# A change to a kernel

A Trainium2 kernel in Tile. Each change is traced through the code before it is run; then its result is given, and at the end why.

## The inputs

From the reference program:

~~~python
D_MODEL = 1024
BATCH = 1
SEQ = 512
DEPTH = 2
N_A_LAYERS = DEPTH // 2
N_B_LAYERS = DEPTH - N_A_LAYERS
EPS = 1e-6
PLE_DIM = 256
D_FF = ((8 * D_MODEL // 3 + 255) // 256) * 256
A_KEY_DIM = 128
A_HEADS = D_MODEL // A_KEY_DIM
A_VAL_DIM = D_MODEL // A_HEADS
A_WIDTH = A_HEADS * A_KEY_DIM
A_CHUNK = 64
B_HEADS = 16
B_NOPE = 128
B_ROPE = 64
B_VDIM = 128
B_Q_LORA = 512
B_KV_LORA = 256
Q_BLOCK = 128
ROPE_THETA = 10000.0
kernel_name = 'yoco_hgrn2_mla_macaron_ple'
_drawn_inputs = setup_inputs
def setup_inputs(seed: int = 0) -> dict:
    key = jax.random.key(seed)
    ks = jax.random.split(key, 24)
    f32 = jnp.float32
    def w(k, shape, fan_in):
        return jax.random.normal(k, shape, f32) * (fan_in ** -0.5)
    def gain(k, shape):
        return 1.0 + 0.02 * jax.random.normal(k, shape, f32)
    offset = jax.random.randint(ks[2], (BATCH, 1), 0, 1024, dtype=jnp.int32)
    positions = offset + jnp.arange(SEQ, dtype=jnp.int32)[None, :]
    return {
        'x': jax.random.normal(ks[0], (BATCH, SEQ, D_MODEL), f32),
        'p': jax.random.normal(ks[1], (DEPTH, BATCH, SEQ, PLE_DIM), f32),
        'positions': positions,
        'norm_gains': gain(ks[3], (DEPTH, 4, D_MODEL)),
        'ffn_w_in': w(ks[4], (DEPTH, 2, D_MODEL, 2 * D_FF), D_MODEL),
        'ffn_w_out': w(ks[5], (DEPTH, 2, D_FF, D_MODEL), D_FF),
        'ple_w_gate': w(ks[6], (DEPTH, D_MODEL, D_MODEL), D_MODEL),
        'ple_w_in': w(ks[7], (DEPTH, PLE_DIM, D_MODEL), PLE_DIM),
        'a_w_in': w(ks[8], (N_A_LAYERS, D_MODEL, 4 * A_WIDTH), D_MODEL),
        'a_lb_logits': 0.1 * jax.random.normal(ks[9], (N_A_LAYERS + 1, A_WIDTH), f32),
        'a_out_gain': gain(ks[10], (N_A_LAYERS, A_VAL_DIM)),
        'a_w_out': w(ks[11], (N_A_LAYERS, A_WIDTH, D_MODEL), A_WIDTH),
        'kv_norm_in': gain(ks[12], (D_MODEL,)),
        'kv_w_down': w(ks[13], (D_MODEL, B_KV_LORA + B_ROPE), D_MODEL),
        'kv_latent_norm': gain(ks[14], (B_KV_LORA,)),
        'kv_w_up': w(ks[15], (B_KV_LORA, B_HEADS * (B_NOPE + B_VDIM)), B_KV_LORA),
        'b_w_dq': w(ks[16], (N_B_LAYERS, D_MODEL, B_Q_LORA), D_MODEL),
        'b_q_norm': gain(ks[17], (N_B_LAYERS, B_Q_LORA)),
        'b_w_uq': w(ks[18], (N_B_LAYERS, B_Q_LORA, B_HEADS * (B_NOPE + B_ROPE)), B_Q_LORA),
        'b_w_out': w(ks[19], (N_B_LAYERS, B_HEADS * B_VDIM, D_MODEL), B_HEADS * B_VDIM),
        'final_norm': gain(ks[20], (D_MODEL,)),
    }
def setup_inputs(seed=0):
    import zlib
    import numpy as np
    out = dict(_drawn_inputs(seed))
    spreads = {}
    factors = {'a_out_gain': 5.632,
     'kv_norm_in': 8.0,
     'kv_latent_norm': 8.0,
     'b_q_norm': 8.0,
     'final_norm': 2.949}
    for name, (base, spread) in spreads.items():
        noise = np.random.default_rng([zlib.crc32(name.encode()), seed]).standard_normal(out[name].shape)
        drawn = base * np.exp(spread * noise) if base else spread * noise
        out[name] = __import__('jax').numpy.asarray(drawn.astype(out[name].dtype))
    for name, factor in factors.items():
        out[name] = (out[name] * factor).astype(out[name].dtype)
    return out
~~~

## The kernel

This version passes the check below. Parts that the changes do not touch are left out, as marked.

~~~python
from contextlib import ExitStack
import numpy as np
import concourse.bass as bass
import concourse.tile as tile
from concourse import mybir
from concourse._compat import with_exitstack
F32 = mybir.dt.float32
F32R = mybir.dt.float32r
I32 = mybir.dt.int32
AF = mybir.ActivationFunctionType
ALU = mybir.AluOpType
AX = mybir.AxisListType
P = 128
T = 512
NT = T // P
D = 1024
KC = D // P
DFF = 2816
NF = DFF // P
NH = NF // 2
A_HEADS = 8
B_HEADS = 16
EPS = 1e-6
WB = 8
STEPS = [1, 4, 16]
MASKED = -(2.0 ** 100)
MAGIC = 12582912.0
TWO_PI_1 = 6.28125
TWO_PI_2 = float(np.float32(2.0 * np.pi - 6.28125).view(np.uint32).__and__(np.uint32(0xFFFFF000)).view(np.float32))
TWO_PI_3 = float(np.float32(2.0 * np.pi - 6.28125 - TWO_PI_2))
PI_LOW = float(np.nextafter(np.float32(np.pi), np.float32(0)))
V_GAIN = 0
V_KVIN = 64
V_FIN = 72
V_LAT = 80
V_QN = 82
V_AOUT = 86
V_LB = 87
V_N = 103
C_ID = 0
C_J = 128
C_MASK = 256
C_FREQ = 768
C_SIGN = 769
C_N = 770
@with_exitstack
def kernel_body(
    ctx: ExitStack,
    tc: tile.TileContext,
    xT: bass.AP,
    pT: bass.AP,
    pos: bass.AP,
    wall: bass.AP,
    vec: bass.AP,
    cst: bass.AP,
    msk: bass.AP,
    outT: bass.AP,
):
    nc = tc.nc
    act, dve, pool, pe = nc.scalar, nc.vector, nc.gpsimd, nc.tensor
    cpool = ctx.enter_context(tc.tile_pool(name="cpool", bufs=1))
    wpool = ctx.enter_context(tc.tile_pool(name="wpool", bufs=1))
    spool = ctx.enter_context(tc.tile_pool(name="spool", bufs=1))
    tpool = ctx.enter_context(tc.tile_pool(name="tpool", bufs=1))
    qpool = ctx.enter_context(tc.tile_pool(name="qpool", bufs=1))
    psum = ctx.enter_context(tc.tile_pool(name="psum", bufs=1, space=bass.MemoryType.PSUM))
    count = [0]
    def name(s):
        count[0] += 1
        return f"{s}{count[0]}"
    def slot(s="s", dt=F32, tag="s"):
        return spool.tile([P, T], dt, tag=tag, bufs=BUFS[tag], name=name(s))
    def tiny(n=4):
        return tpool.tile([P, n], F32, tag="t", bufs=40, name=name("t"))
    def mm_bank():
        return psum.tile([P, T], F32, tag="mm", bufs=4, name=name("mm"))
    def aux_bank():
        return psum.tile([P, T], F32, tag="aux", bufs=4, name=name("aux"))
    BUFS = {"s": 38, "v": 9, "r": 14, "o": 8, "p": 6, "b": 4}
    FETCH_OFF = 200
    EV_OFF = 400
    vc = cpool.tile([P, V_N], F32, name="vc")
    cs = cpool.tile([P, C_N], F32, name="cs")
    ident = cs[:, C_ID : C_ID + P]
    mhalf = cpool.tile([P, NT], F32, name="mhalf")
    dve.memset(mhalf, -0.5)
    ones = cpool.tile([P, 1], F32, name="ones")
    dve.memset(ones, 1.0)
    jmat = cs[:, C_J : C_J + P]
    stream = {"n": 0, "tiles": 0, "ready": [], "now": None}
    def soon(n):
        return tc.high_priority(offset=n)
    def fetch(pieces=1):
        i = stream["tiles"]
        stream["tiles"] += 1
        raw = wpool.tile([P, WB * P], F32, tag="raw", bufs=3, name=name("raw"))
        nc.sync.dma_start(raw, wall[i])
        hi = wpool.tile([P, WB * P], F32R, tag="whi", bufs=3, name=name("whi"))
        lo = wpool.tile([P, WB * P], F32R, tag="wlo", bufs=3, name=name("wlo"))
        n = WB * P // pieces
        for p in range(pieces):
            s = slice(p * n, (p + 1) * n)
            act.copy(hi[:, s], raw[:, s])
            dve.tensor_tensor(out=lo[:, s], in0=raw[:, s], in1=hi[:, s].bitcast(F32), op=ALU.subtract)
        stream["ready"].append((hi, lo))
    def block(n=1):
        j = stream["n"] % WB
        if j == 0:
            if not stream["ready"]:
                with soon(FETCH_OFF if stream["tiles"] > 8 else 0):
                    fetch()
            stream["now"] = stream["ready"].pop(0)
        assert j + n <= WB
        stream["n"] += n
        s = slice(j * P, (j + n) * P)
        return tuple(w[:, s] for w in stream["now"])
    def mm3(out, a, b, first, last):
        pe.matmul(out, a[0], b[0], start=first, stop=False)
        pe.matmul(out, a[0], b[1], start=False, stop=False)
        pe.matmul(out, a[1], b[0], start=False, stop=last)
    def chain(rhs):
        ps = mm_bank()
        n = len(rhs)
        for k in range(n):
            mm3(ps, block(), rhs[k], k == 0, k == n - 1)
        return ps
    def split(src, scale=None, tag="s"):
        hi, lo = slot("hi", F32R, tag), slot("lo", F32R, tag)
        if scale is None:
            act.copy(hi, src)
            dve.tensor_tensor(out=lo, in0=src, in1=hi.bitcast(F32), op=ALU.subtract)
        else:
            act.activation(hi, src, AF.Copy, scale=scale)
            dve.scalar_tensor_tensor(
                out=lo, in0=src, scalar=scale, in1=hi.bitcast(F32), op0=ALU.mult, op1=ALU.subtract
            )
        return hi, lo
    class Stats:
        def __init__(self, n):
            self.n, self.acc, self.seen = n, None, 0
        def add(self, src):
            self.seen += 1
            sq = slot("sq", F32, "r")
            act.activation(sq, src, AF.Square)
            if self.acc is None:
                self.acc = sq
            else:
                eng = dve if self.seen == self.n else pool
                eng.tensor_tensor(out=self.acc, in0=self.acc, in1=sq, op=ALU.add)
        def sums(self):
            return column_sums(self.acc)
        def columns(self, sums=None):
            v, r = tiny(), tiny()
            dve.tensor_scalar(
                out=v, in0=self.sums() if sums is None else sums, scalar1=1.0 / (self.n * P), scalar2=EPS, op0=ALU.mult, op1=ALU.add
            )
            pool.tensor_tensor(out=r, in0=v, in1=mhalf, op=ALU.pow)
            return r
    def column_dots(*srcs):
        pt = aux_bank()
        for j in range(NT):
            for i, src in enumerate(srcs):
                pe.matmul(
                    pt[:, j : j + 1], src[:, j * P : (j + 1) * P], ones[:, 0:1],
                    start=i == 0, stop=i == len(srcs) - 1,
                )
        return pt[:, 0:NT]
    def column_sums(src):
        pt = aux_bank()
        for j in range(NT):
            pe.transpose(pt[:, j * P : (j + 1) * P], src[:, j * P : (j + 1) * P], ident)
        r = tiny()
        dve.tensor_reduce(out=r, in_=pt.rearrange("p (j q) -> p j q", j=NT), axis=AX.X, op=ALU.add)
        return r
    def spread(r):
        pb = aux_bank()
        for j in range(NT):
            pe.transpose(pb[:, j * P : (j + 1) * P], r[:, j : j + 1].to_broadcast([P, P]), ident)
        return pb
    def rows(stats, sums=None):
        r = stats.columns(sums)
        pb = spread(r)
        rb = slot("rb", F32, "b")
        act.copy(rb, pb)
        return r, rb
    x = [slot("x") for _ in range(KC)]
    def load(c):
        nc.sync.dma_start(x[c], xT[c * P : (c + 1) * P, :])
    def gain(col, c):
        return vc[:, col + c : col + c + 1]
    def ffn(xg, rb, post, beside=None, primed=()):
        primed = list(primed)
        for half in range(2):
            hidden = []
            for f in range(NH):
                pg, pu = (primed.pop(0) if primed else chain(xg) for _ in range(2))
                g = slot("g", F32, "r")
                dve.tensor_tensor(out=g, in0=pg, in1=rb, op=ALU.mult)
                act.activation(g, g, AF.Silu)
                pool.tensor_tensor(out=g, in0=g, in1=rb, op=ALU.mult)
                dve.tensor_tensor(out=g, in0=pu, in1=g, op=ALU.mult)
                hidden.append(split(g, None, "o" if f < 4 else "v" if f < 8 else "s"))
                if half == 1 and f == 5 and beside is not None:
                    beside()
            for m in range(KC):
                po = chain(hidden)
                dve.scalar_tensor_tensor(
                    out=x[m], in0=po, scalar=0.5, in1=x[m], op0=ALU.mult, op1=ALU.add
                )
                if half == 1:
                    post(m)
    class Next:
        def __init__(self, cols, stats=True):
            self.cols = cols
            self.xg = [[] for _ in cols]
            self.stats = Stats(KC)
        def __call__(self, m):
            for i, col in enumerate(self.cols):
                self.xg[i].append(split(x[m], gain(col, m)))
            self.stats.add(x[m])
    def gcol(layer, i):
        return V_GAIN + (layer * 4 + i) * KC
    def bounds():
        lbt = tpool.tile([P, 6 * A_HEADS], F32, tag="lb", bufs=1, name="lbt")
        lg0 = vc[:, V_LB : V_LB + A_HEADS]
        lg1 = vc[:, V_LB + A_HEADS : V_LB + 2 * A_HEADS]
        part = [lbt[:, i * A_HEADS : (i + 1) * A_HEADS] for i in range(6)]
        dve.tensor_tensor(out=part[0], in0=lg0, in1=lg1, op=ALU.max)
        dve.tensor_tensor(out=part[1], in0=lg0, in1=part[0], op=ALU.subtract)
        dve.tensor_tensor(out=part[2], in0=lg1, in1=part[0], op=ALU.subtract)
        act.activation(lbt[:, 3 * A_HEADS : 5 * A_HEADS], lbt[:, A_HEADS : 3 * A_HEADS], AF.Exp)
        dve.tensor_tensor(out=part[5], in0=part[3], in1=part[4], op=ALU.add)
        dve.reciprocal(part[0], part[5])
        dve.tensor_tensor(out=part[1], in0=part[3], in1=part[0], op=ALU.mult)
        dve.tensor_scalar(out=part[2], in0=part[1], scalar1=-1.0, scalar2=1.0, op0=ALU.mult, op1=ALU.add)
        return part[1], part[2]
    def hgrn(xg, stats, lower, upper, post):
        rt, rb = rows(stats)
        mk = slot("mk", I32)
        nc.scalar.dma_start(mk[:, 0 : 96 * len(STEPS)], msk)
        outs = [None] * A_HEADS
        place = [(0, 0), (1, 0), (2, 0), (1, 384)]
        def values(p):
            w = [block(2) for _ in range(KC)]
            tiles = []
            for i in range(2):
                pv = mm_bank()
                with soon(EV_OFF):
                    hi, lo = slot("vhi", F32R, "v"), slot("vlo", F32R, "v")
                for n in range(2):
                    j = 2 * i + n
                    cols = slice(256 * n, 256 * n + 256)
                    for k in range(KC):
                        xs = tuple(a[:, j * P : (j + 1) * P] for a in xg[k])
                        mm3(pv[:, cols], xs, w[k], k == 0, k == KC - 1)
                    with soon(EV_OFF):
                        act.activation(hi[:, cols], pv[:, cols], AF.Copy, scale=rt[:, j : j + 1])
                        dve.scalar_tensor_tensor(
                            out=lo[:, cols], in0=pv[:, cols], scalar=rt[:, j : j + 1], in1=hi[:, cols].bitcast(F32),
                            op0=ALU.mult, op1=ALU.subtract,
                        )
                tiles.append((hi, lo))
            return [
                [
                    tuple(a[:, 256 * (j % 2) + P * e : 256 * (j % 2) + P * e + P] for a in tiles[j // 2])
                    for j in range(NT)
                ]
                for e in range(2)
            ]
        def keys(h):
            pf = chain(xg)
            pq = chain(xg)
            with soon(EV_OFF):
                f, k, q, run = slot("f"), slot("k"), slot("q"), slot("T")
                dve.tensor_tensor(out=f, in0=pf, in1=rb, op=ALU.mult)
                dve.scalar_tensor_tensor(
                    out=q, in0=pq, scalar=float(P) ** -0.5, in1=rb, op0=ALU.mult, op1=ALU.mult
                )
                act.activation(k, f, AF.Sigmoid, scale=-1.0)
                act.activation(f, f, AF.Sigmoid)
                pool.tensor_scalar(
                    out=f, in0=f, scalar1=upper[:, h : h + 1], scalar2=lower[:, h : h + 1], op0=ALU.mult, op1=ALU.add
                )
                pool.tensor_scalar(out=k, in0=k, scalar1=upper[:, h : h + 1], scalar2=1.0, op0=ALU.mult, op1=ALU.mult)
                decay, at = [], 0
                def room(n, c):
                    nonlocal at
                    at += n
                    return run[:, at - n : at].rearrange("p (b c) -> p b c", c=c)
# ... lines 290 to 307 left out
        def recur(res, f, k, q, decay, v):
# ... lines 309 to 317 left out
            qq = qpool.tile([P, 2 * T], F32, tag="qq", bufs=2, name=name("qq"))
# ... lines 319 to 371 left out
            def double(t, m):
                nb = T // (2 * m)
                qd = q.rearrange("p (b h m) -> p b h m", h=2, m=m)
                kd = k.rearrange("p (b h m) -> p b h m", h=2, m=m)
                dve.tensor_tensor(
                    out=qd[:, :, 1, :], in0=qd[:, :, 1, :], in1=t[:, :, 0:1].to_broadcast([P, nb, m]), op=ALU.mult
                )
                pool.tensor_tensor(
                    out=kd[:, :, 0, :], in0=kd[:, :, 0, :], in1=t[:, :, 1:2].to_broadcast([P, nb, m]), op=ALU.mult
                )
# ... lines 382 to 432 left out
        def gate(h):
            pg = chain(xg)
            with soon(EV_OFF):
                g = slot("g", F32, "s")
                dve.tensor_tensor(out=g, in0=pg, in1=rb, op=ALU.mult)
                act.activation(g, g, AF.Sigmoid)
            return g
        def finish(h, o1, sg):
            dve.scalar_tensor_tensor(
                out=o1, in0=o1, scalar=vc[:, V_AOUT : V_AOUT + 1], in1=sg, op0=ALU.mult, op1=ALU.mult
            )
            outs[h] = split(o1, None, "o")
        def project(half):
            for m in range(KC):
                po = chain(outs[4 * half : 4 * half + 4])
                with soon(EV_OFF):
                    dve.tensor_tensor(out=x[m], in0=po, in1=x[m], op=ALU.add)
                    if half == 1:
                        post(m)
# ... lines 452 to 472 left out
        project(1)
    def embed(layer):
        pp = []
        for c in range(2):
            raw = slot("p", F32, "r")
            nc.scalar.dma_start(raw, pT[layer, c * P : (c + 1) * P, :])
            pp.append(split(raw, None, "p"))
        return pp
    def ple(xg, pp, rb, post, n=KC):
        emb = []
        for m in range(KC):
            ps = chain(pp)
            e = slot("e", F32, "o")
            act.copy(e, ps)
            emb.append(e)
        for m in range(n):
            pg = chain(xg)
            g = slot("g", F32, "s")
            dve.tensor_tensor(out=g, in0=pg, in1=rb, op=ALU.mult)
            act.activation(g, g, AF.Sigmoid)
            dve.tensor_tensor(out=g, in0=g, in1=emb[m], op=ALU.mult)
            dve.tensor_tensor(out=x[m], in0=x[m], in1=g, op=ALU.add)
            post(m)
        return emb
    def last(xg, pp, rb):
        scaled, stats, halves = [], Stats(KC - 1), []
        def post(m):
            stats.add(x[m])
            o = slot("xf")
            act.activation(o, x[m], AF.Copy, scale=gain(V_FIN, m))
            scaled.append(o)
        m = KC - 1
        emb = ple(xg, pp, rb, post, m)
        w = [block() for _ in range(KC)]
        half = T // 2
        for h in range(2):
            s = slice(h * half, (h + 1) * half)
            pg = mm_bank()
            for k in range(KC):
                mm3(pg[:, 0:half], w[k], tuple(a[:, s] for a in xg[k]), k == 0, k == KC - 1)
            g = slot("g", F32, "v")[:, 0:half]
            dve.tensor_tensor(out=g, in0=pg[:, 0:half], in1=rb[:, s], op=ALU.mult)
            act.activation(g, g, AF.Sigmoid)
            dve.tensor_tensor(out=g, in0=g, in1=emb[m][:, s], op=ALU.mult)
            dve.tensor_tensor(out=g, in0=x[m][:, s], in1=g, op=ALU.add)
            sq = slot("sq", F32, "r")[:, 0:half]
            act.activation(sq, g, AF.Square)
            sums = aux_bank()
            js = range(h * NT // 2, (h + 1) * NT // 2)
            for j in js:
                c = slice(j * P, (j + 1) * P)
                pe.matmul(sums[:, j : j + 1], stats.acc[:, c], ones, start=True, stop=False)
                pe.matmul(sums[:, j : j + 1], sq[:, c.start - s.start : c.stop - s.start], ones, start=False, stop=True)
            v, q = tiny(2), tiny(2)
            act.activation(v, sums[:, js[0] : js[-1] + 1], AF.Copy, scale=1.0 / D, bias=EPS)
            pool.tensor_tensor(out=q, in0=v, in1=mhalf[:, 0:2], op=ALU.pow)
            r = aux_bank()[:, 0:half]
            for n in range(2):
                pe.transpose(r[:, n * P : (n + 1) * P], q[:, n : n + 1].to_broadcast([P, P]), ident)
            halves.append((s, g, r))
        for s, g, r in halves:
            view = outT[:, s].rearrange("(i c p) t -> i p c t", c=2, p=P)
            for i in range(KC // 2):
                o = slot("o").rearrange("p (c t) -> p c t", c=2)
                for c in range(2):
                    n = 2 * i + c
                    if n == m:
                        dve.scalar_tensor_tensor(
                            out=o[:, c], in0=g, scalar=gain(V_FIN, m), in1=r, op0=ALU.mult, op1=ALU.mult
                        )
                    else:
                        dve.tensor_tensor(out=o[:, c], in0=scaled[n][:, s], in1=r, op=ALU.mult)
                nc.sync.dma_start(view[i], o)
    def rotary():
        pi_ = slot("pos", I32, "r")
        nc.scalar.dma_start(pi_, pos.to_broadcast([P, T]))
        pf = slot("posf", F32, "r")
        dve.tensor_copy(pf, pi_)
        ang = slot("ang", F32, "r")
        dve.tensor_scalar(
            out=ang, in0=pf, scalar1=cs[:, C_FREQ : C_FREQ + 1], scalar2=None, op0=ALU.mult
        )
        def nearest(src, unit):
            t, k = slot("t", F32, "r"), slot("k", F32, "r")
            dve.tensor_scalar(out=t, in0=src, scalar1=1.0 / unit, scalar2=MAGIC, op0=ALU.mult, op1=ALU.add)
            dve.tensor_scalar(out=k, in0=t, scalar1=-MAGIC, scalar2=unit, op0=ALU.add, op1=ALU.mult)
            return k
        kt = slot("kt", F32, "r")
        dve.tensor_scalar(out=kt, in0=ang, scalar1=1.0 / (2.0 * np.pi), scalar2=None, op0=ALU.mult)
        kn = nearest(kt, 1.0)
        kh = nearest(kn, 2048.0)
        kl = slot("kl", F32, "r")
        dve.tensor_tensor(out=kl, in0=kn, in1=kh, op=ALU.subtract)
        r = ang
        for c in (TWO_PI_1, TWO_PI_2, TWO_PI_3):
            for kk in (kh, kl):
                new = slot("r", F32, "r")
                dve.scalar_tensor_tensor(out=new, in0=kk, scalar=-c, in1=r, op0=ALU.mult, op1=ALU.add)
                r = new
        rc = slot("rc", F32, "r")
        dve.tensor_scalar(out=rc, in0=r, scalar1=PI_LOW, scalar2=-PI_LOW, op0=ALU.min, op1=ALU.max)
        ra, rq = slot("ra", F32, "r"), slot("rq", F32, "r")
        dve.scalar_tensor_tensor(out=ra, in0=rc, scalar=-1.0, in1=rc, op0=ALU.mult, op1=ALU.max)
        dve.tensor_scalar(
            out=rq, in0=ra, scalar1=-1.0, scalar2=float(np.float32(np.pi / 2)), op0=ALU.mult, op1=ALU.add
        )
        sin, cos = slot("sin", F32, "p"), slot("cos", F32, "p")
        act.activation(sin, rc, AF.Sin)
        act.activation(cos, rq, AF.Sin)
        return sin, cos
    class Shared:
        def __init__(self):
            self.banks = [aux_bank() for _ in range(3)]
            self.xk = {}
        def take(self, c):
            self.xk[c] = split(x[c], gain(V_KVIN, c))
        def add(self, c):
            xk = self.xk.pop(c)
            for m in range(3):
                mm3(self.banks[m], block(), xk, c == 0, c == KC - 1)
        def finish(self, rb):
            self.st = Stats(2)
            self.lat = []
            for m in range(2):
                c = slot("c")
                dve.tensor_tensor(out=c, in0=self.banks[m], in1=rb, op=ALU.mult)
                self.st.add(c)
                self.lat.append(c)
            self.kr = slot("kr")
            dve.tensor_tensor(out=self.kr, in0=self.banks[2], in1=rb, op=ALU.mult)
    def shared(sh, sin, cos):
        st, lat, kr = sh.st, sh.lat, sh.kr
        tab = slot("tab")
        pool.tensor_scalar(out=tab[0:64, :], in0=cos[0:64, :], scalar1=1.0, scalar2=1.0, op0=ALU.mult, op1=ALU.mult)
        pool.tensor_scalar(
            out=tab[64:128, :], in0=sin[64:128, :], scalar1=cs[64:128, C_SIGN : C_SIGN + 1], scalar2=1.0,
            op0=ALU.mult, op1=ALU.mult,
        )
        kt = slot("kt")
        dve.tensor_tensor(out=kt, in0=kr, in1=tab, op=ALU.mult)
        pj = aux_bank()
        pe.matmul(pj, jmat, kt, start=True, stop=True)
        krope = split(pj)
        _, rc = rows(st)
        cn = []
        for m in range(2):
            c = slot("cn")
            dve.scalar_tensor_tensor(
                out=c, in0=lat[m], scalar=gain(V_LAT, m), in1=rc, op0=ALU.mult, op1=ALU.mult
            )
            cn.append(split(c))
        return cn, krope
    def mla(xg, stats, cn, krope, sin, cos, post):
        _, rb = rows(stats)
        st = Stats(4)
        cq = []
        for m in range(4):
            ps = chain(xg)
            c = slot("cq")
            dve.tensor_tensor(out=c, in0=ps, in1=rb, op=ALU.mult)
            st.add(c)
            cq.append(split(c, gain(V_QN, m)))
        rq = st.columns()
        sc = tiny()
        dve.tensor_scalar(out=sc, in0=rq, scalar1=float(192.0 ** -0.5), scalar2=None, op0=ALU.mult)
        def rope(group):
            pa, pb = chain(cq), chain(cq)
            qa, qb, ta, tb = (slot("rt", F32, "p") for _ in range(4))
            act.copy(qa, pa)
            act.copy(qb, pb)
            dve.tensor_tensor(out=ta, in0=qa, in1=cos, op=ALU.mult)
            pool.tensor_tensor(out=tb, in0=qb, in1=sin, op=ALU.mult)
            dve.tensor_tensor(out=ta, in0=ta, in1=tb, op=ALU.subtract)
            h1, l1 = split(ta, None, "b")
            dve.tensor_tensor(out=qb, in0=qb, in1=cos, op=ALU.mult)
            pool.tensor_tensor(out=qa, in0=qa, in1=sin, op=ALU.mult)
            dve.tensor_tensor(out=qb, in0=qb, in1=qa, op=ALU.add)
            h2, l2 = split(qb, None, "b")
            res = []
            for j in range(4):
                d = slot("qr", F32R)
                s = slice(32 * j, 32 * j + 32)
                for i, src in enumerate((h1, h2, l1, l2)):
                    nc.sync.dma_start(d[32 * i : 32 * i + 32, :].bitcast(F32), src[s, :].bitcast(F32))
                res.append(d)
            return res
        def values(p):
            w = [block(2) for _ in range(2)]
            tiles = []
            for i in range(2):
                pv = mm_bank()
                for n in range(2):
                    j = 2 * i + n
                    for k in range(2):
                        ck = tuple(a[:, j * P : (j + 1) * P] for a in cn[k])
                        mm3(pv[:, 256 * n : 256 * n + 256], ck, w[k], k == 0, k == 1)
                tiles.append(split(pv, None, "v"))
            return [
                [
                    tuple(a[:, 256 * (j % 2) + P * e : 256 * (j % 2) + P * e + P] for a in tiles[j // 2])
                    for j in range(NT)
                ]
                for e in range(2)
            ]
        def scores(qr):
            pk = chain(cn)
            kk = split(pk)
            pq = chain(cq)
            qq = split(pq)
            pt = [slot("P", F32, "r") for _ in range(3)]
            where = [(1, 384), (2, 0), (1, 0), (0, 0)]
            den = tiny()
            res = []
            for i in range(NT):
                w = (i + 1) * P
                qs = slice(i * P, w)
                ps = aux_bank()
                s = ps[:, 0:w]
                mm3(s, (qq[0][:, qs], qq[1][:, qs]), (kk[0][:, 0:w], kk[1][:, 0:w]), True, False)
                pe.matmul(s, qr[:, qs], krope[0][:, 0:w], start=False, stop=False)
                pe.matmul(s, qr[:, qs], krope[1][:, 0:w], start=False, stop=True)
                b, o = where[i]
                p = pt[b][:, o : o + w]
                mx, nb = tiny(1), tiny(1)
                dve.tensor_tensor_reduce(
                    out=p, in0=s, in1=cs[:, C_MASK + T - w : C_MASK + T], scale=1.0, scalar=-3.0e38,
                    op0=ALU.add, op1=ALU.max, accum_out=mx,
                )
                dve.tensor_scalar(
                    out=nb, in0=mx, scalar1=sc[:, i : i + 1], scalar2=-1.0, op0=ALU.mult, op1=ALU.mult
                )
                act.activation(p, p, AF.Exp, bias=nb, scale=sc[:, i : i + 1], accum_out=den[:, i : i + 1])
                rl = tiny(1)
                dve.reciprocal(rl, den[:, i : i + 1])
                pool.tensor_scalar(out=p, in0=p, scalar1=rl, scalar2=1.0, op0=ALU.mult, op1=ALU.mult)
                res.append(p)
            return res
        def weigh(prob, v):
            place = [(0, 0), (1, 0), (2, 0), (1, 384)]
            banks = [aux_bank() for _ in range(3)]
            for i in range(NT):
                for j in range(i + 1):
                    b, o = place[j]
                    o += (i - j) * P
                    pe.transpose(banks[b][:, o : o + P], prob[i][:, j * P : (j + 1) * P], ident)
            at = []
            for b, w in ((0, 512), (1, 512), (2, 256)):
                hi, lo = slot("ph", F32R, "r"), slot("pl", F32R, "r")
                act.copy(hi[:, 0:w], banks[b][:, 0:w])
                dve.tensor_tensor(
                    out=lo[:, 0:w], in0=banks[b][:, 0:w], in1=hi[:, 0:w].bitcast(F32), op=ALU.subtract
# ... lines 724 to 731 left out
        outs = []
        def project(n, part):
            pair = outs[2 * n : 2 * n + 2]
            for m in range(part * KC // 2, (part + 1) * KC // 2):
                po = chain(pair[::-1] if n < B_HEADS // 2 - 1 else pair)
                dve.tensor_tensor(out=x[m], in0=po, in1=x[m], op=ALU.add)
                if n == B_HEADS // 2 - 1:
                    post(m)
        qr, vals = rope(0), values(0)
        last = None
        for h in range(B_HEADS):
            ahead = h < B_HEADS - 1
            rotated, value = qr[h % 4], vals[h % 2]
            if h % 4 == 3 and ahead:
                qr = rope(h // 4 + 1)
            if h % 2 == 1 and ahead:
                vals = values(h // 2 + 1)
            pr = scores(rotated)
            if last is not None:
                outs.append(weigh(*last))
            last = (pr, value)
# ... lines 753 to 755 left out
        outs.append(weigh(*last))
        for part in range(2):
            project(B_HEADS // 2 - 1, part)
    first = Next([gcol(0, 0)])
    primed, heads = [mm_bank() for _ in range(4)], []
    def prime(c, *ks):
        for k in ks:
            w = tuple(a[:, k * P : (k + 1) * P] for a in heads[c])
            mm3(primed[c], w, first.xg[0][k], k == 0, k == KC - 1)
    def head(pieces=1):
        fetch(pieces)
        heads.append(stream["ready"].pop(0))
        stream["n"] += WB
    with tc.manual_schedule(engines={mybir.EngineType.SP, mybir.EngineType.PE}):
        nc.sync.dma_start(vc, vec)
        load(0)
        first(0)
        head(4)
        prime(0, 0)
        for m in range(1, KC):
            load(m)
            first(m)
            if m == 2:
                head(2)
                prime(0, 1, 2)
                prime(1, 0, 1, 2)
            if m == 4:
                head(2)
                for c in range(2):
                    prime(c, 3, 4)
                prime(2, *range(5))
            if m == 5:
                nc.sync.dma_start(cs, cst)
            if m > 4:
                for c in range(3):
                    if m < KC - 1:
                        prime(c, m)
        sums = first.stats.sums()
        for c in range(3):
            prime(c, KC - 1)
        head()
        rb = rows(first.stats, sums)[1]
        prime(3, *range(KC))
    tables, held = [], []
    n1 = Next([gcol(0, 1)])
    def prepare():
        tables.extend(rotary())
        tables.extend(bounds())
    ffn(first.xg[0], rb, n1, prepare, primed)
    sin, cos, lower, upper = tables
    n2 = Next([gcol(0, 2)])
    hgrn(n1.xg[0], n1.stats, lower, upper, n2)
    n3 = Next([gcol(0, 3)])
    ffn(n2.xg[0], rows(n2.stats)[1], n3, lambda: held.append(embed(0)))
    n4 = Next([gcol(1, 0)])
    rb = rows(n3.stats)[1]
    sh = Shared()
    def both(m):
        n4(m)
        sh.take(m)
        if m > 0:
            sh.add(m - 1)
    ple(n3.xg[0], held[0], rb, both)
    sh.add(KC - 1)
    rb = rows(n4.stats)[1]
    sh.finish(rb)
    cn, krope = shared(sh, sin, cos)
    n5 = Next([gcol(1, 1)])
    ffn(n4.xg[0], rb, n5)
    n6 = Next([gcol(1, 2)])
    mla(n5.xg[0], n5.stats, cn, krope, sin, cos, n6)
    n7 = Next([gcol(1, 3)])
    ffn(n6.xg[0], rows(n6.stats)[1], n7, lambda: held.append(embed(1)))
    last(n7.xg[0], held[1], rows(n7.stats)[1])
def _blocks(w):
    k, m = w.shape
    return w.reshape(k // P, P, m // P, P).transpose(2, 0, 1, 3).reshape(-1, P, P)
def _rows(w):
    k, m = w.shape
    return w.reshape(k // P, P, m // P, P).transpose(0, 2, 1, 3).reshape(-1, P, P)
def _stream(i):
    out = []
    def ffn(l, n):
        wi = i["ffn_w_in"][l, n]
        wo = i["ffn_w_out"][l, n]
        for half in range(2):
            for f in range(half * NH, half * NH + NH):
                out.append(_blocks(wi[:, f * P : (f + 1) * P]))
                out.append(_blocks(wi[:, DFF + f * P : DFF + (f + 1) * P]))
            out.append(_blocks(wo[half * NH * P : (half + 1) * NH * P]))
    def ple(l, beside=None):
        out.append(_blocks(i["ple_w_in"][l]))
        for m in range(KC):
            out.append(_blocks(i["ple_w_gate"][l][:, m * P : (m + 1) * P]))
            if beside is not None and m > 0:
                out.append(_blocks(beside[(m - 1) * P : m * P]))
        if beside is not None:
            out.append(_blocks(beside[(KC - 1) * P :]))
    ffn(0, 0)
    wa = i["a_w_in"][0]
    wq, wf, wi, wg = (wa[:, n * D : (n + 1) * D] for n in range(4))
    wo = i["a_w_out"][0]
    def head(w, h, n=1):
        return w[:, h * P : (h + n) * P]
    pairs = A_HEADS // 2
    for p in range(-1, pairs):
        if p < pairs - 1:
            out.append(_rows(head(wi, 2 * p + 2, 2)))
            for h in (2 * p + 2, 2 * p + 3):
                out.append(_blocks(head(wf, h)))
                out.append(_blocks(head(wq, h)))
        if p > 0:
            out.extend(_blocks(head(wg, 2 * p - 2 + e)) for e in range(2))
        if p == pairs - 1:
            out.extend(_blocks(head(wg, 2 * p + e)) for e in range(2))
    out.append(_blocks(wo[: 4 * P]))
    out.append(_blocks(wo[4 * P :]))
    ffn(0, 1)
    wd = i["kv_w_down"]
    x1, x2 = wd[:, 256:288], wd[:, 288:320]
    ple(0, np.concatenate([wd[:, :256], x1, x2, x2, x1], axis=1))
    ffn(1, 0)
    out.append(_blocks(i["b_w_dq"][0]))
    wq = i["b_w_uq"][0].reshape(512, B_HEADS, 192)
    wk = i["kv_w_up"].reshape(256, B_HEADS, 256)
    wo = i["b_w_out"][0]
    def turned(g):
        g = slice(4 * g, 4 * g + 4)
        out.append(_blocks(wq[:, g, 128:160].reshape(512, P)))
        out.append(_blocks(wq[:, g, 160:192].reshape(512, P)))
    def valued(p):
        out.append(_rows(wk[:, 2 * p : 2 * p + 2, 128:].reshape(256, 2 * P)))
    turned(0)
    valued(0)
    def project(n, part):
        a, b, c = 2 * n * P, (2 * n + 1) * P, (2 * n + 2) * P
        rows = [wo[a:b], wo[b:c]]
        if n < B_HEADS // 2 - 1:
            rows = rows[::-1]
        out.append(_blocks(np.concatenate(rows, axis=0)[:, part * D // 2 : (part + 1) * D // 2]))
    for h in range(B_HEADS):
        ahead = h < B_HEADS - 1
        if h % 4 == 3 and ahead:
            turned(h // 4 + 1)
        if h % 2 == 1 and ahead:
            valued(h // 2 + 1)
        out.append(_blocks(wk[:, h, :128]))
        out.append(_blocks(wq[:, h, :128]))
        if h > 2:
            project((h - 1) // 2 - 1, 1 - h % 2)
    project(B_HEADS // 2 - 2, 1)
    for part in range(2):
        project(B_HEADS // 2 - 1, part)
    ffn(1, 1)
    ple(1)
    w = np.concatenate(out, axis=0)
    n = w.shape[0]
    assert n % WB == 0
    return np.ascontiguousarray(w.reshape(n // WB, WB, P, P).transpose(0, 2, 1, 3)).reshape(n // WB, P, WB * P)
def _constants():
    c = np.zeros((P, C_N), np.float32)
# ... lines 917 to 921 left out
    c[:, C_FREQ] = np.tile(freq, 4)
# ... lines 923 to 927 left out
        first = 4 * m * (t // (3 * m)) + m * (t % (3 * m) // m)
        masks.append(((s >= first) & (s < first + m)).astype(np.int32))
    return c, np.concatenate(masks, axis=1)
def _columns(v):
    return np.ascontiguousarray(np.asarray(v).reshape(-1, P).T)
def kernel(**inputs):
# ... lines 934 to 959 left out
    args = [
        nc.dram_tensor(f"in_{k}", a.shape, mybir.dt.from_np(a.dtype), kind="ExternalInput").ap()
        for k, a in arrays.items()
    ]
    args.append(nc.dram_tensor("out_0_dram", (D, T), F32, kind="ExternalOutput").ap())
# ... lines 965 to 969 left out
~~~

## The check

Each version is built for the chip and then run in the instruction-level simulator with its race detector on. The run must end, and the outputs must be finite and agree with the reference within bounds. A version can fail by a data race, a semaphore race, a deadlock, NaN or inf, wrong values, a read of memory that it has not written, or a refusal by the build. The simulator fills memory that was never written with NaN and refuses most reads of bytes that still belong to an earlier tile. Tile gives a tile its slot at its first write; tiles of one tag take their slots in the order in which the code first writes them, while other ready work may be reordered; a deadlock over slots is found when the kernel is built.

## Change 1, to the kernel above

~~~diff
--- before.py
+++ after.py
@@ -17,7 +17,9 @@
 KC = D // P
 DFF = 2816
 NF = DFF // P
-NH = NF // 2
+GROUPS = [(0, 8), (8, 16), (16, 22)]
+PLAIN = 2
+HT = T // 2
 A_HEADS = 8
 B_HEADS = 16
 EPS = 1e-6
@@ -76,7 +78,7 @@
         return psum.tile([P, T], F32, tag="mm", bufs=4, name=name("mm"))
     def aux_bank():
         return psum.tile([P, T], F32, tag="aux", bufs=4, name=name("aux"))
-    BUFS = {"s": 38, "v": 9, "r": 14, "o": 8, "p": 6, "b": 4}
+    BUFS = {"s": 40, "v": 8, "r": 12, "o": 8, "p": 6, "b": 2}
     FETCH_OFF = 200
     EV_OFF = 400
     vc = cpool.tile([P, V_N], F32, name="vc")
@@ -90,11 +92,11 @@
     stream = {"n": 0, "tiles": 0, "ready": [], "now": None}
     def soon(n):
         return tc.high_priority(offset=n)
-    def fetch(pieces=1):
-        i = stream["tiles"]
-        stream["tiles"] += 1
-        raw = wpool.tile([P, WB * P], F32, tag="raw", bufs=3, name=name("raw"))
+    def raw_tile(i):
+        raw = wpool.tile([P, WB * P], F32, tag="raw", bufs=5, name=name("raw"))
         nc.sync.dma_start(raw, wall[i])
+        return raw
+    def halves_of(raw, pieces=1):
         hi = wpool.tile([P, WB * P], F32R, tag="whi", bufs=3, name=name("whi"))
         lo = wpool.tile([P, WB * P], F32R, tag="wlo", bufs=3, name=name("wlo"))
         n = WB * P // pieces
@@ -102,7 +104,11 @@
             s = slice(p * n, (p + 1) * n)
             act.copy(hi[:, s], raw[:, s])
             dve.tensor_tensor(out=lo[:, s], in0=raw[:, s], in1=hi[:, s].bitcast(F32), op=ALU.subtract)
-        stream["ready"].append((hi, lo))
+        return hi, lo
+    def fetch(pieces=1):
+        i = stream["tiles"]
+        stream["tiles"] += 1
+        stream["ready"].append(halves_of(raw_tile(i), pieces))
     def block(n=1):
         j = stream["n"] % WB
         if j == 0:
@@ -188,26 +194,130 @@
         nc.sync.dma_start(x[c], xT[c * P : (c + 1) * P, :])
     def gain(col, c):
         return vc[:, col + c : col + c + 1]
-    def ffn(xg, rb, post, beside=None, primed=()):
+    def mixes(nx):
+        col, xg = nx.cols[0], nx.xg[0]
+        res = []
+        for i in range(KC // 2):
+            be, bo = slot("be", F32, "r"), slot("bo", F32, "r")
+            for b, m in ((be, 2 * i), (bo, 2 * i + 1)):
+                pool.tensor_scalar(out=b, in0=x[m], scalar1=gain(col, m), scalar2=1.0, op0=ALU.mult, op1=ALU.mult)
+            ta, tb = slot("ta", F32, "r"), slot("tb", F32, "r")
+            one, two = slice(0, HT), slice(HT, T)
+            dve.tensor_tensor(out=ta[:, one], in0=be[:, one], in1=be[:, two], op=ALU.subtract)
+            dve.tensor_tensor(out=ta[:, two], in0=bo[:, two], in1=be[:, two], op=ALU.subtract)
+            dve.scalar_tensor_tensor(
+                out=tb[:, one], in0=ta[:, one], scalar=-1.0, in1=bo[:, two], op0=ALU.mult, op1=ALU.subtract
+            )
+            dve.scalar_tensor_tensor(
+                out=tb[:, two], in0=tb[:, one], scalar=-1.0, in1=bo[:, one], op0=ALU.mult, op1=ALU.subtract
+            )
+            sa, sb = split(ta), split(tb)
+            e, o = xg[2 * i], xg[2 * i + 1]
+            res.append([
+                tuple(a[:, t] for a in part)
+                for part, t in ((e, one), (o, one), (o, two), (sb, two), (sa, one), (sb, one), (sa, two))
+            ])
+        return [[r[n] for r in res] for n in range(7)]
+    def product(out, w, b, first):
+        for e in range(2):
+            for i in range(KC // 2):
+                s = slice((4 * e + i) * P, (4 * e + i + 1) * P)
+                o = out[:, e * HT : (e + 1) * HT]
+                for n, (u, v) in enumerate(((0, 0), (0, 1), (1, 0))):
+                    pe.matmul(
+                        o, w[u][:, s], b[i][v], start=first and e + i + n == 0, stop=False, skip_group_check=True
+                    )
+    def pair(b, rb):
+        n = stream["tiles"]
+        stream["tiles"] += 4
+        stream["n"] += 4 * WB
+        assert not stream["ready"] and stream["n"] % WB == 0
+        two = lambda a: a.rearrange("p (f t) -> p f t", f=2)
+        rbt = [rb[:, h * HT : (h + 1) * HT].unsqueeze(1).to_broadcast([P, 2, HT]) for h in range(2)]
+        g = qpool.tile([P, 2 * T], F32, tag="qq", bufs=2, name=name("g"))
+        gt = [g.rearrange("p (f h t) -> p f h t", f=2, h=2)[:, :, h, :] for h in range(2)]
+        def summed(i, j):
+            raw = raw_tile(n + i)
+            nc.gpsimd.dma_start(raw, wall[n + j], accum_op=ALU.add)
+            return raw
+        with soon(FETCH_OFF):
+            ra = raw_tile(n)
+            w = halves_of(ra)
+        bx = aux_bank()
+        product(bx, w, b[0], True)
+        e1 = mm_bank()
+        with soon(EV_OFF):
+            act.copy(e1, bx)
+        with soon(FETCH_OFF):
+            rs = summed(2, 3)
+            w = halves_of(rs)
+        bz = aux_bank()
+        product(bz, w, b[4], True)
+        s5 = slot("s5", F32, "r")
+        with soon(EV_OFF):
+            act.copy(s5, bz)
+        with soon(FETCH_OFF):
+            dve.tensor_tensor(out=ra, in0=rs, in1=ra, op=ALU.add)
+            w = halves_of(ra)
+        product(bx, w, b[5], False)
+        e2 = mm_bank()
+        with soon(EV_OFF):
+            dve.tensor_tensor(out=e2, in0=bx, in1=s5, op=ALU.add)
+        with soon(FETCH_OFF):
+            rc = raw_tile(n + 1)
+            w = halves_of(rc)
+        product(e1, w, b[1], False)
+        with soon(EV_OFF):
+            dve.tensor_tensor(out=gt[0], in0=two(e1), in1=rbt[0], op=ALU.mult)
+        with soon(FETCH_OFF):
+            w = halves_of(summed(0, 2))
+        product(bx, w, b[6], False)
+        e3 = mm_bank()
+        with soon(EV_OFF):
+            act.copy(e3, bx)
+            dve.tensor_tensor(out=s5, in0=bx, in1=s5, op=ALU.add)
+        with soon(FETCH_OFF):
+            dve.tensor_tensor(out=rc, in0=ra, in1=rc, op=ALU.add)
+            w = halves_of(rc)
+        product(e2, w, b[2], False)
+        with soon(EV_OFF):
+            dve.tensor_tensor(out=gt[1], in0=two(e2), in1=rbt[1], op=ALU.mult)
+            act.activation(g, g, AF.Silu)
+        with soon(FETCH_OFF):
+            w = halves_of(raw_tile(n + 3))
+        product(e3, w, b[3], False)
+        with soon(EV_OFF):
+            for h, u in ((1, s5), (0, e3)):
+                dve.scalar_tensor_tensor(out=gt[h], in0=two(u), scalar=-1.0, in1=gt[h], op0=ALU.mult, op1=ALU.mult)
+        return [g[:, f * T : (f + 1) * T] for f in range(2)]
+    def ffn(nx, rb, post, beside=None, primed=()):
         primed = list(primed)
-        for half in range(2):
+        xg, b = nx.xg[0], None
+        for lo, hi in GROUPS:
             hidden = []
-            for f in range(NH):
-                pg, pu = (primed.pop(0) if primed else chain(xg) for _ in range(2))
-                g = slot("g", F32, "r")
-                dve.tensor_tensor(out=g, in0=pg, in1=rb, op=ALU.mult)
-                act.activation(g, g, AF.Silu)
-                pool.tensor_tensor(out=g, in0=g, in1=rb, op=ALU.mult)
-                dve.tensor_tensor(out=g, in0=pu, in1=g, op=ALU.mult)
-                hidden.append(split(g, None, "o" if f < 4 else "v" if f < 8 else "s"))
-                if half == 1 and f == 5 and beside is not None:
-                    beside()
+            def keep(h):
+                hidden.append(split(h, None, "o" if len(hidden) < 4 else "v"))
+            for f in range(lo, hi):
+                if f < PLAIN:
+                    pg, pu = (primed.pop(0) if primed else chain(xg) for _ in range(2))
+                    g = slot("g", F32, "r")
+                    dve.tensor_tensor(out=g, in0=pg, in1=rb, op=ALU.mult)
+                    act.activation(g, g, AF.Silu)
+                    dve.tensor_tensor(out=g, in0=pu, in1=g, op=ALU.mult)
+                    keep(g)
+                    if f == 0:
+                        b = mixes(nx)
+                elif f % 2 == 0:
+                    for h in pair(b, rb):
+                        keep(h)
+                    if f == 18 and beside is not None:
+                        beside()
             for m in range(KC):
                 po = chain(hidden)
-                dve.scalar_tensor_tensor(
-                    out=x[m], in0=po, scalar=0.5, in1=x[m], op0=ALU.mult, op1=ALU.add
-                )
-                if half == 1:
+                t = slot("t", F32, "r")
+                dve.scalar_tensor_tensor(out=t, in0=po, scalar=0.5, in1=rb, op0=ALU.mult, op1=ALU.mult)
+                dve.tensor_tensor(out=x[m], in0=t, in1=x[m], op=ALU.add)
+                if hi == NF:
                     post(m)
     class Next:
         def __init__(self, cols, stats=True):
@@ -643,11 +753,11 @@
             dve.tensor_tensor(out=ta, in0=qa, in1=cos, op=ALU.mult)
             pool.tensor_tensor(out=tb, in0=qb, in1=sin, op=ALU.mult)
             dve.tensor_tensor(out=ta, in0=ta, in1=tb, op=ALU.subtract)
-            h1, l1 = split(ta, None, "b")
+            h1, l1 = split(ta)
             dve.tensor_tensor(out=qb, in0=qb, in1=cos, op=ALU.mult)
             pool.tensor_tensor(out=qa, in0=qa, in1=sin, op=ALU.mult)
             dve.tensor_tensor(out=qb, in0=qb, in1=qa, op=ALU.add)
-            h2, l2 = split(qb, None, "b")
+            h2, l2 = split(qb)
             res = []
             for j in range(4):
                 d = slot("qr", F32R)
@@ -801,12 +911,12 @@
     def prepare():
         tables.extend(rotary())
         tables.extend(bounds())
-    ffn(first.xg[0], rb, n1, prepare, primed)
+    ffn(first, rb, n1, prepare, primed)
     sin, cos, lower, upper = tables
     n2 = Next([gcol(0, 2)])
     hgrn(n1.xg[0], n1.stats, lower, upper, n2)
     n3 = Next([gcol(0, 3)])
-    ffn(n2.xg[0], rows(n2.stats)[1], n3, lambda: held.append(embed(0)))
+    ffn(n2, rows(n2.stats)[1], n3, lambda: held.append(embed(0)))
     n4 = Next([gcol(1, 0)])
     rb = rows(n3.stats)[1]
     sh = Shared()
@@ -821,11 +931,11 @@
     sh.finish(rb)
     cn, krope = shared(sh, sin, cos)
     n5 = Next([gcol(1, 1)])
-    ffn(n4.xg[0], rb, n5)
+    ffn(n4, rb, n5)
     n6 = Next([gcol(1, 2)])
     mla(n5.xg[0], n5.stats, cn, krope, sin, cos, n6)
     n7 = Next([gcol(1, 3)])
-    ffn(n6.xg[0], rows(n6.stats)[1], n7, lambda: held.append(embed(1)))
+    ffn(n6, rows(n6.stats)[1], n7, lambda: held.append(embed(1)))
     last(n7.xg[0], held[1], rows(n7.stats)[1])
 def _blocks(w):
     k, m = w.shape
@@ -838,11 +948,14 @@
     def ffn(l, n):
         wi = i["ffn_w_in"][l, n]
         wo = i["ffn_w_out"][l, n]
-        for half in range(2):
-            for f in range(half * NH, half * NH + NH):
-                out.append(_blocks(wi[:, f * P : (f + 1) * P]))
-                out.append(_blocks(wi[:, DFF + f * P : DFF + (f + 1) * P]))
-            out.append(_blocks(wo[half * NH * P : (half + 1) * NH * P]))
+        sides = [_blocks(wi[:, c : c + DFF]).reshape(NF, KC, P, P) for c in (0, DFF)]
+        for lo, hi in GROUPS:
+            for f in range(lo, hi):
+                if f < PLAIN:
+                    out.extend(side[f] for side in sides)
+                elif f % 2 == 0:
+                    out.extend(side[f + e, odd::2] for side in sides for odd in range(2) for e in range(2))
+            out.append(_blocks(wo[lo * P : hi * P]))
     def ple(l, beside=None):
         out.append(_blocks(i["ple_w_in"][l]))
         for m in range(KC):
~~~

### Trace

1. Hunks in order.
 - Constants: `NH` goes; `GROUPS` (8, 8 and 6 feature blocks), `PLAIN = 2` and `HT = 256` arrive.
 - `BUFS`: s 38→40, v 9→8, r 14→12, b 4→2.
 - `fetch` becomes `raw_tile` and `halves_of`; tag `raw` goes 3→5 bufs.
 - New `mixes` (tags r and s), `product` (half-bank matmuls) and `pair` (four weight tiles, qq, r, aux and mm banks, accumulating DMAs on gpsimd).
 - `ffn` takes `nx`, has three groups, and moves one `rb` factor to the output.
 - `rope` splits go from tag b to tag s.
 - `ffn` callers pass the `Next` object; `_stream` reorders the feed-forward weights.

2. Weight order. In `pair`, the host emits, for side, odd, e, `side[f + e, odd::2]`. Four blocks for e=0 and four for e=1 make one tile, so n is gate-even, n+1 gate-odd, n+2 up-even, n+3 up-odd. `product` reads block `4 * e + i`, which matches. Tiles per ffn: 2 plain f × 2 + 10 pairs × 4 + 22 output blocks × 8 / 8 = 66, equal to the old 22·2 + 22. Group outputs of 8·8, 8·8 and 6·8 blocks are whole tiles, so `stream["n"] % WB == 0` holds at each pair. `ready` is empty there, since `block` pops what it fetches.

3. Algebra. With A11..A22 in that tile order and B11 = be one, B12 = be two, B21 = bo one, B22 = bo two: ta one = B11−B12, ta two = B22−B12, tb one = B12−B11−B22, tb two = −tb one − B21 = B11−B12+B22−B21. The list gives b[4] = tb two, paired with A21+A22 from `summed(2, 3)`; the lists for b[3] (`sb, two`), b[4] (`sa, one`), b[5] (`sb, one`) and b[6] (`sa, two`) must be read by position, so the first statement is wrong.

4. Correction by position: b[3] = tb two, b[4] = B11−B12, b[5] = tb one, b[6] = B22−B12. Products: bx = A11·B11; bz = (A21+A22)(B11−B12); then ra = A21+A22+A11 is formed with `op=ALU.add`. Is A11 sign-correct? The sum is A21+A22+A11, against b[5] = −(B11−B12+B22). Under the substitution A11→−A11 in Winograd's form, bx + s5 + A12·B22 must equal A11·B12+A12·B22. The expression bx after b[5] is A11B11 −(A11+A21+A22)(B11−B12+B22); adding (A21+A22)(B11−B12) leaves A11B12 − (A11+A21+A22)B22. The third weight, rc = ra + A12 = A11+A12+A21+A22, times b[2] = B22 gives A11B12 + A12·B22, as wanted. Gate column two closes. The up results are negated and the final `scalar=-1.0` restores them: bx + (A11+A21)(B22−B12) + s5 = −A21B12 − A22B22 in column two. Values close there.

5. PSUM bits. `e1` is filled by `act.copy` and then takes `product(e1, w, b[1], False)`. Do the matmuls add? The Trainium skill's PSUM page says engine writes leave `has_written` alone, and a matmul without `first_mm` adds where the bit is set. Each mm bank last saw a full 512-column `chain` or prime, or a full product. In `values` of `hgrn` a second start clears half the bits, but full `chain` results of `project` follow on the four rotating banks. `bx` starts once, at e=0, i=0, n=0; the e=1 half finds clear bits and overwrites. Sound.

6. Accumulating DMAs. `nc.gpsimd.dma_start(raw, wall[n + j], accum_op=ALU.add)` follows a plain DMA into the same raw tile; the DMA page places accumulate on gpsimd and asks for a wait on the earlier DMA. Tile tracks both as writes of one tile and emits that wait. Shapes and dtype are equal, fp32.

7. Space, near the limit, in bytes per partition: 76 slots × 2048 = 155648; raw 5·4096 + whi and wlo 6·4096 = 45056; qq 8192; vc 412, cs 3080, tiny 40·16 = 640, lb 192, mhalf 16, ones 4. Sum 213240, or 213952 with 32-byte padding. The skill's SBUF page gives about 208 KiB usable (212992). The old total was about 2048 lower. The new total therefore sits a few hundred bytes above that figure. How `nc` is built, and with what scratch, is in the omitted lines of `kernel`, so a refusal is possible but not settled.

8. Slots of tag s, first ffn. x holds 8 and `first.xg` holds 16. `mixes` runs `sa, sb = split(ta), split(tb)` four times, and each split takes hi and lo: 16 slots. 8 + 16 + 16 = 40, exactly `BUFS["s"]`. `hidden` uses o (4·2) and v (4·2), exactly 8 each. Next-stage splits come only in `post` when `hi == NF`, after the last pair's products have released xg and the mixes. It fits with nothing to spare.

9. The second ffn: `hgrn` leaves no s tile needed later; `lower` and `upper` sit in lb, sin and cos in p. 40 again. The fourth: after `mla`, `cn` and `krope` have no further reader. 40 again.

10. The third ffn, `ffn(n4, rb, n5)`. Does something else in s live across it? `cn, krope = shared(sh, sin, cos)` is written before it. `krope = split(pj)` uses the default tag s: 2 slots. `cn.append(split(c))` for two m: 4 slots. Both are read in `mla` (`mm3(pv..., ck, w[k]...)`, `krope[0][:, 0:w]`), after this ffn. So x 8 + n4.xg 16 + 6 = 30 are held, leaving 10.

11. `mixes(nx)` needs 16. i=0 and i=1 take 8, i=2's `split(ta)` takes 2, and the hi of i=2's `split(tb)` has no slot. Can a release come? n4.xg pieces are read by b[0], b[1] and b[2] of every pair up to f=20; mixes i=0 likewise. Each pair's product loops over i to 3 and so needs the unwritten mixes. x is kept to the end, and cn and krope wait for `mla`, which needs n5.xg from this ffn. Every holder waits on a later reader that waits on the mixes: a cycle on every schedule. The old code peaked at 30 plus 6 hidden slots, 36 of 38.

12. Weighing. The slot cycle in the third ffn follows from printed lines alone and does not depend on order. The space overrun would also stop the build, but hangs on an approximate limit and unseen set-up. The forecast is a deadlock over tag s, found at build.

Verdict before the run: it deadlocks (chance of passing: 5 in 100).

### Result

The version was refused by the build.

~~~text
ValueError: Not enough space for pool "qpool" with 8 kb per partition, max_allocated=0 in MemoryType.SB. There was 6.90625 kb per partition left
  Pool allocated at kernel.py:67
  line 1079, in kernel: kernel_body(tc, *args)
~~~

## Trying a fix

Step 7 found it: after the earlier pools 6.90625 of the 8 KiB of `qpool` remain, 1120 bytes too few. One `raw` buffer, 4096 bytes, supplies that. Steps 10 and 11 still stand, so three `lat` and `kr` tiles in `p` replace six `s` slots.

~~~diff
--- before.py
+++ after.py
@@ -94,5 +94,5 @@
         return tc.high_priority(offset=n)
     def raw_tile(i):
-        raw = wpool.tile([P, WB * P], F32, tag="raw", bufs=5, name=name("raw"))
+        raw = wpool.tile([P, WB * P], F32, tag="raw", bufs=4, name=name("raw"))
         nc.sync.dma_start(raw, wall[i])
         return raw
@@ -705,9 +705,9 @@
             self.lat = []
             for m in range(2):
-                c = slot("c")
+                c = slot("c", F32, "p")
                 dve.tensor_tensor(out=c, in0=self.banks[m], in1=rb, op=ALU.mult)
                 self.st.add(c)
                 self.lat.append(c)
-            self.kr = slot("kr")
+            self.kr = slot("kr", F32, "p")
             dve.tensor_tensor(out=self.kr, in0=self.banks[2], in1=rb, op=ALU.mult)
     def shared(sh, sin, cos):
@@ -930,7 +930,7 @@
     rb = rows(n4.stats)[1]
     sh.finish(rb)
-    cn, krope = shared(sh, sin, cos)
     n5 = Next([gcol(1, 1)])
     ffn(n4, rb, n5)
+    cn, krope = shared(sh, sin, cos)
     n6 = Next([gcol(1, 2)])
     mla(n5.xg[0], n5.stats, cn, krope, sin, cos, n6)
~~~

`qpool` then has 2976 bytes to spare. `rs` can free its `raw` slot before the fifth tile of `pair`. In the third feed-forward `s` peaks at exactly 40 and `p` at 5 of 6, while one `r` slot holds the statistics. `shared` reads no weight blocks, so the stream order stands. The risks are the smaller `r`, `v` and `b` counts in left-out lines of `hgrn`, and the accumulation into engine-written PSUM. Chance of passing: 70 in 100.

The patched version passed the check.

The run confirms that the smaller `raw` tag lets `qpool` fit and that nothing else stops the patched version, which was not run on a chip. The patch cures the refusal. It gives up one of the two added `raw` buffers, and the overlap of `shared` with the third feed-forward. The slot cycle of steps 10 and 11 was never run, so moving `lat`, `kr` and the call is not proven necessary.

## Why change 1 failed

Every tag's buffers take their padded size for the whole kernel, because all pools stay open in one `ExitStack`, so the pools must fit together whatever is live at a time. The rule is Tile's padding to 32 bytes per partition, and the message settles the limit. Added to the sums below, its 7072 free bytes give 212832, which is 160 less than 208 KiB; the printed lines do not show what accounts for the 160.

- `spool`: 76 slots of 2048 bytes, 152 KiB.
- `wpool`: 11 tiles of 4096 bytes, 44 KiB.
- `cpool`: 416 + 3104 + 32 + 32 = 3584 bytes.
- `tpool`: 40 tiles of 32 bytes plus 192, 1472 bytes.

The kernel before had 79 slots and 9 weight tiles, 158 + 36 KiB, which is 2 KiB less, so `qpool` fitted with 928 bytes over. The change gives up three slots (6 KiB) but adds two raw tiles (8 KiB).

On a chip. The build refuses this version, so no program exists and nothing reaches a chip.

The trace in hindsight. Step 7 reached the right number, 213952 bytes, and then set it aside: "a refusal is possible but not settled". The padded sum is 960 bytes above 212992. The printed tiles and the 32-byte padding already put the total over even the skill's figure of about 208 KiB, and the omitted set-up could hardly be assumed to give more.

Step 12 then ranked the slot cycle first, although the refusal came at pool allocation.

That cycle (steps 10 and 11) was not run, because the refusal came first. The patched version does not have it: `lat` and `kr` wait in tag p, and `shared` makes the six s tiles of `cn` and `krope` only after the third feed-forward, leaving 8 + 16 + 16 = 40 there.

Step 3 gives b[4] as tb two, which step 4 corrects by position. Step 4 then says that bx + s5 + A12·B22 must equal A11·B12+A12·B22. That is false: bx + s5 also holds −(A11+A21+A22)B22, and the product of the full sum `rc` with b[2] cancels it, as the rest of that step works out.

Step 5 says a second start "clears half the bits"; it clears the whole bank, and the matmul then sets its own half.

To carry over. When a change trades slots in one pool for tiles in another, sum every SBUF pool that is open at the same time, with its 32-byte padding; a total above the usable limit is a refusal to weigh ahead of any slot cycle.
